# A change to a kernel

A Trainium2 kernel in raw Bass. Each change is traced through the code before it is run; then its result is given, and at the end why.

## The inputs

From the reference program:

~~~python
D_MODEL = 1024
BATCH = 1
SEQ = 512
DEPTH = 2
D_MIX = D_MODEL
CA = D_MIX // 2
A_GROUPS = 8
CONV_WIDTH = 31
CB = D_MIX // 2
GB = 4
DB = CB // GB
CHUNK = 128
N_HEADS = 16
HEAD_DIM = D_MIX // N_HEADS
Q_BLOCK = 128
D_FF = 2816
N_EVEN = (DEPTH + 1) // 2
N_ODD = DEPTH // 2
EPS = 1e-6
kernel_name = "hybrid_conv_gmlp_stickbreaking_macaron"
_drawn_inputs = setup_inputs
def setup_inputs(seed: int = 0) -> dict:
    key = jax.random.key(seed)
    ks = iter(jax.random.split(key, 32))
    f32 = jnp.float32
    def nrm(shape, fan_in):
        return jax.random.normal(next(ks), shape, f32) * (fan_in ** -0.5)
    def gain(shape):
        return 1.0 + 0.02 * jax.random.normal(next(ks), shape, f32)
    def bias(shape, s=0.02):
        return s * jax.random.normal(next(ks), shape, f32)
    return {
        "x": jax.random.normal(next(ks), (BATCH, SEQ, D_MODEL), f32),
        "g_ffn1": gain((DEPTH, D_MODEL)),
        "w_ffn1_gate": nrm((DEPTH, D_MODEL, D_FF), D_MODEL),
        "w_ffn1_up": nrm((DEPTH, D_MODEL, D_FF), D_MODEL),
        "w_ffn1_down": nrm((DEPTH, D_FF, D_MODEL), D_FF),
        "g_mix": gain((DEPTH, D_MODEL)),
        "w_in_ab": nrm((N_EVEN, D_MODEL, 2 * CA + 2 * CB), D_MODEL),
        "conv_w": nrm((N_EVEN, CONV_WIDTH, CA), CONV_WIDTH),
        "conv_b": bias((N_EVEN, CA)),
        "ln_a_g": gain((N_EVEN, CA)),
        "ln_a_b": bias((N_EVEN, CA)),
        "ln_v_g": gain((N_EVEN, GB, DB)),
        "ln_v_b": bias((N_EVEN, GB, DB)),
        "sp_w": nrm((N_EVEN, GB, CHUNK, CHUNK), CHUNK),
        "sp_b": 1.0 + bias((N_EVEN, GB, CHUNK), 0.1),
        "w_out_ab": nrm((N_EVEN, CA + CB, D_MODEL), CA + CB),
        "w_qkv": nrm((N_ODD, D_MODEL, 3 * D_MIX), D_MODEL),
        "w_o": nrm((N_ODD, D_MIX, D_MODEL), D_MIX),
        "g_ffn2": gain((DEPTH, D_MODEL)),
        "w_ffn2_gate": nrm((DEPTH, D_MODEL, D_FF), D_MODEL),
        "w_ffn2_up": nrm((DEPTH, D_MODEL, D_FF), D_MODEL),
        "w_ffn2_down": nrm((DEPTH, D_FF, D_MODEL), D_FF),
        "g_final": gain((D_MODEL,)),
    }
def setup_inputs(seed=0):
    import zlib
    import numpy as np
    out = dict(_drawn_inputs(seed))
    spreads = {}
    factors = {'g_ffn1': 4.817,
     'g_mix': 2.753,
     'conv_b': 3.974,
     'ln_a_g': 7.214,
     'ln_a_b': 7.502,
     'ln_v_g': 7.275,
     'ln_v_b': 7.749,
     'g_ffn2': 6.987,
     'g_final': 2.824}
    for name, (base, spread) in spreads.items():
        noise = np.random.default_rng([zlib.crc32(name.encode()), seed]).standard_normal(out[name].shape)
        drawn = base * np.exp(spread * noise) if base else spread * noise
        out[name] = __import__('jax').numpy.asarray(drawn.astype(out[name].dtype))
    for name, factor in factors.items():
        out[name] = (out[name] * factor).astype(out[name].dtype)
    return out
~~~

## The kernel

This version passes the check below. Parts that the changes do not touch are left out, as marked.

~~~python
from contextlib import ExitStack
import concourse.bass as bass
from concourse import mybir
F32 = mybir.dt.float32
F32R = mybir.dt.float32r
ALU = mybir.AluOpType
ACT = mybir.ActivationFunctionType
AX = mybir.AxisListType
P = 128
S = 512
D = 1024
DT = D // P
TT = S // P
# ... lines 14 to 16 left out
CA = 512
CT = CA // P
TAPS = 31
PAD = TAPS - 1
GB = 4
# ... lines 22 to 27 left out
HF = FT // 2
# ... lines 29 to 41 left out
RING = 4
GROUP = 4
TAIL = 2
RING_AT = [1, 2, 3, 0]
DOWN_AT = [(r + 3) % RING for r in RING_AT]
# ... lines 47 to 53 left out
NORM_CONV, NORM_ATT, NORM_FINAL = 1, 4, 6
Q1B, Q1A, Q2A, Q2B = range(4)
PAIRS = [(0, 2), (2, 3), (3, 4)]
PARTS = 2 * len(PAIRS) + 2
# ... lines 58 to 67 stand in the diff
FIN = [(0, 0, 4), (0, 1, 5), (0, 2, 6), (0, 3, 7), (1, 0, 1), (1, 1, 2), (1, 2, 3), (1, 3, 4)]
EXP_LN_SET = 6
def trunk_kernel(nc, x, g_ffn1, w_ffn1_gate, w_ffn1_up, w_ffn1_down, g_mix, w_in_ab, conv_w, conv_b,
                 ln_a_g, ln_a_b, ln_v_g, ln_v_b, sp_w, sp_b, w_out_ab, w_qkv, w_o, g_ffn2,
                 w_ffn2_gate, w_ffn2_up, w_ffn2_down, g_final, out):
    ctx = ExitStack()
    with ctx:
        def sb(name, shape, dt=F32, scope=ctx):
            return scope.enter_context(nc.sbuf_tensor(name, shape, dt))
        def sem(name):
            return ctx.enter_context(nc.semaphore(name))
# ... lines 79 to 82 left out
        sq = sb("sq", [P, S])
# ... lines 84 to 88 left out
        ones = sb("ones", [P, P])
        neg_ones = sb("neg_ones", [P, P], F32R)
        neg_tri = sb("neg_tri", [P, P], F32R)
        ident = sb("ident", [P, P])
        params = sb("params", [P, PARAM_ROWS])
        taps = sb("taps", [P, TAPS * CT])
        eps_col = sb("eps_col", [P, 1])
        eps_root = sb("eps_root", [P, 1])
        ps = ctx.enter_context(nc.psum_tensor("ps", [P, 8, 512], F32))
# ... lines 98 to 105 left out
            chain = sb("chain", [P, 2, 1024], scope=ffn_scope)
# ... lines 107 to 114 left out
        with ExitStack() as conv_scope:
            a_pad = sb("a_pad", [P, CT, PAD + S], scope=conv_scope)
            y = sb("y", [P, CT, S], scope=conv_scope)
            v_mean = sb("v_mean", [P, TT, GB], scope=conv_scope)
            v_stat = sb("v_stat", [P, TT, GB], scope=conv_scope)
            v_rstd = sb("v_rstd", [P, TT, GB], scope=conv_scope)
            rinv2 = sb("rinv2", [P, TT], scope=conv_scope)
            g_buf = sb("g_buf", [P, 2, S], scope=conv_scope)
            sp_rows = sb("sp_rows", [P, GB, P], scope=conv_scope)
# ... lines 124 to 131 stand in the diff
                diags_early = [sb(f"diags_early_{part}", [P, EARLY, P], F32R, early_scope) for part in ("hi", "lo")]
            u = sb("u", [P, GB, S], scope=conv_scope)
# ... lines 134 to 145 stand in the diff
            qk_lo = sb("qk_lo", [P, 2, 2, S], F32R, att_scope)
            prob = sb("prob", [P, SCORES], scope=att_scope)
            prob_hi = sb("prob_hi", [P, SCORES], F32R, att_scope)
            prob_lo = sb("prob_lo", [P, SCORES], F32R, att_scope)
            keep = sb("keep", [P, SCORES], scope=att_scope)
            keep_hi = sb("keep_hi", [P, SCORES], F32R, att_scope)
            keep_lo = sb("keep_lo", [P, SCORES], F32R, att_scope)
            o_att = sb("o_att", [P, DT, S], scope=att_scope)
# ... lines 154 to 160 left out
        biases_loaded = sem("biases_loaded")
        mixer_params = sem("mixer_params")
# ... lines 163 to 183 left out
        chain_loaded = [sem("chain_loaded0"), sem("chain_loaded1")]
        t1_first_made = sem("t1_first_made")
        t1_made = sem("t1_made")
# ... lines 187 to 215 left out
        taps_hi_made = sem("taps_hi_made")
        taps_lo_made = sem("taps_lo_made")
        diags_made = sem("diags_made")
# ... lines 219 to 223 left out
        late_added = sem("late_added")
        v_scaled = sem("v_scaled")
        v_centred = sem("v_centred")
        v_squared = sem("v_squared")
# ... lines 228 to 234 stand in the diff
        u_scaled = sem("u_scaled")
        mixed = sem("mixed")
        b_made = sem("b_made")
# ... lines 238 to 248 stand in the diff
        a_silu = sem("a_silu")
        a_hi_made = sem("a_hi_made")
        a_lo_made = sem("a_lo_made")
# ... lines 252 to 280 left out
        fin_odd = sem("fin_odd")
        out_stored = sem("out_stored")
        ffn_weights = [(w_ffn1_gate[0], w_ffn1_up[0], w_ffn1_down[0]),
# ... lines 284 to 290 stand in the diff
            return (c + 1) % 2 if c < C_ATT else c % 2
        stage_c = stage[:, :, :].rearrange("p (s a) c -> p s (a c)", s=2)
        w_hi_c = w_hi[:, :, :].rearrange("p (s a) c -> p s (a c)", s=2)
# ... lines 294 to 302 left out
        class Step:
# ... lines 304 to 310 left out
            def first(self):
# ... lines 312 to 327 left out
        def three(pe, to, a_hi, a_lo, b_hi, b_lo, start, stop=False):
            pe.matmul(to, a_hi, b_hi, start=start, stop=False, skip_group_check=True)
            pe.matmul(to, a_hi, b_lo, start=False, stop=False, skip_group_check=True)
            return pe.matmul(to, a_lo, b_hi, start=False, stop=stop, skip_group_check=True)
# ... lines 332 to 339 left out
        def _(sp):
            def free_slot(c):
                if c < 2:
                    sp.wait_ge(item_lo_made, FFN_ITEMS - (2 if c == 0 else 0))
                elif C_ATT <= c < C_ATT + 2:
                    sp.wait_ge(item_lo_made, 3 * FFN_ITEMS)
                else:
                    sp.wait_ge(w_hi_made, c - 1)
                    sp.wait_ge(w_lo_made, c - 1)
            def load(c, first, second):
                for n, src in enumerate((first, second)):
                    k, cols = src.shape[1], src.shape[2]
                    at = n * first.shape[1] * cols
                    sp.dma_start(stage_c[:, slot_of(c), at:at + k * cols].rearrange("p (k f) -> p k f", k=k),
                                 src).then_inc(w_loaded[c % 2], 16)
            def load_block(n, item, step):
                sp.dma_start(stage[:, RAW_OF[item], :].rearrange("p (k f) -> p k f", k=KH),
                             gate_block(n, item, step)).then_inc(raw_loaded[RAW_OF[item]], 16)
            def load_chain(n, step, first=W11):
                sp.dma_start(step.chain().rearrange("p (k f) -> p k f", k=KH),
                             gate_block(n, first, step)).then_inc(chain_loaded[step.f % 2], 16)
            def load_first(n):
                if n == 0:
                    load_block(0, W11, Step(0))
                    load_chain(0, Step(0), T3)
                    for item in (T3, W21, W22):
                        load_block(0, item, Step(0))
                    load_chain(0, Step(1))
# ... lines 368 to 374 stand in the diff
                    sp.wait_ge(suffix_summed, HEADS)
                load_chain(n, Step(0))
                for h, half in enumerate(halves):
                    if n == 1:
                        sp.wait_ge(w_lo_made, C_ATT - 1 + h)
                    elif n == 3:
                        sp.wait_ge(w_lo_made, CHUNKS - 1 + h)
                    elif n == 2:
                        sp.wait_ge(item_lo_made, 2 * FFN_ITEMS - (2 if h == 0 else 0))
# ... lines 384 to 391 left out
            def load_ffn(n):
                lo0 = n * FFN_ITEMS
                for f in range(1, HF):
                    if f > 1:
                        sp.wait_ge(item_lo_made, lo0 + ITEMS * (f - 2) + T4 + 1)
                        load_chain(n, Step(f))
                    for item in (W11, T3, W21, W22):
                        sp.wait_ge(item_lo_made, lo0 + ITEMS * (f - 1) + item + 1)
                        if item == W21:
                            sp.wait_ge(t4_made, n * HF + f)
                        elif item == W22:
                            sp.wait_ge(t2_made, n * HF + f)
                        load_block(n, item, Step(f))
                for e, freed in enumerate((W11, W21, T3, W22)):
                    sp.wait_ge(item_lo_made, lo0 + GATE_ITEMS - ITEMS + freed + 1)
                    if freed == W21:
                        sp.wait_ge(t4_made, (n + 1) * HF)
                    load_rows(n, e)
                for e in range(RING, FT):
                    sp.wait_ge(item_lo_made, lo0 + GATE_ITEMS + e - RING + 1)
                    load_rows(n, e)
            def load_cols(c, w, k0, k1, col0, cols):
                free_slot(c)
                mid = (k0 + k1) // 2
                load(c, rows_of(w, k0, mid, slice(col0, col0 + cols)),
# ... lines 417 to 420 left out
            for t in range(TT):
                sp.dma_start(x_tok[:, t, :], x_dram[:, t, :]).then_inc(x_loaded[t], 16)
            load_first(0)
            load_ffn(0)
            w_in, w_out = w_in_ab[0], w_out_ab[0]
            for i in range(CT):
                load_pair(C_CONV + i, w_in, i * P, CA + i * P)
# ... lines 428 to 435 stand in the diff
                load_pair(C_CONV + 6 + i, w_in, 2 * CA + 2 * i * P, 2 * CA + (2 * i + 1) * P)
            for n in range(4):
                k0 = CT if n < 2 else 0
                load_cols(C_CONV + 8 + n, w_out, k0, k0 + 4, (n % 2) * S, S)
# ... lines 440 to 448 left out
            for n in range(4):
                k0 = 4 * (n // 2)
# ... lines 451 to 453 left out
            for n, (half, t, bank) in enumerate(FIN):
                sp.wait_ge(fin_even if n % 2 == 0 else fin_odd, n // 2 + 1)
                cols = slice(half * 512, (half + 1) * 512)
                sp.dma_start(out_dram[:, t, cols], out_tok[:, t, cols]).then_inc(out_stored, 16)
            sp.wait_ge(out_stored, 16 * len(FIN))
        @block.tensor
        def _(pe):
# ... lines 461 to 471 left out
            def tile(slot, n):
                return w_hi_c[:, slot, n * P:(n + 1) * P], w_lo_c[:, slot, n * P:(n + 1) * P]
# ... lines 474 to 539 left out
            def down_item(n, e, at):
                part, slot = PART_S2 + e % 2, (DOWN_AT[n] + e) % RING
# ... lines 542 to 551 left out
            def ffn(n):
# ... lines 553 to 558 left out
                for e in range(FT - TAIL):
# ... lines 560 to 564 left out
                    first = GROUP * (e // HF)
# ... lines 566 to 588 left out
            def v_chunk(slot, k0, bank0, stop):
                for k in range(4):
                    w_h, w_l = w_hi_c[:, slot, k * 512:(k + 1) * 512], w_lo_c[:, slot, k * 512:(k + 1) * 512]
                    for t in range(TT):
                        mm = three(pe, ps[:, bank0 + t, :], xg_hi[:, k0 + k, t * P:(t + 1) * P],
                                   xg_lo[:, k0 + k, t * P:(t + 1) * P], w_h, w_l,
                                   start=(k0 + k == 0), stop=(k0 + k == DT - 1))
                return mm
            pe.wait_ge(consts_made, 1)
            for t in range(TT):
                pe.wait_ge(x_loaded[t], 16)
                for j in range(DT):
                    mm = pe.transpose(ps[:, (j + GROUP) % DT, t * P:(t + 1) * P], x_tok[:, t, j * P:(j + 1) * P], ident[:, :])
# ... lines 602 to 608 stand in the diff
            pe.wait_ge(turned_out, 1)
            ffn(0)
            c0 = C_CONV
            for i in range(CT):
                pe.wait_ge(w_lo_made, c0 + i + 1)
                if i >= 2:
                    pe.wait_ge(a_val_scaled, i - 1)
                s = i % 2
# ... lines 617 to 623 stand in the diff
            mm.then_inc(turned, 1)
            pe.wait_ge(rms_made, NORM_CONV + 1)
            pe.wait_ge(tok_rms_made, 1)
            pe.wait_ge(w_lo_made, c0 + 5)
            v_chunk(slot_of(c0 + 4), 0, 4, False).then_inc(w_used, 1)
            def convolve_diagonal(bank, diags, first):
                taps = diags[0].shape[1]
                for n in range(taps):
                    k = first + n
                    mm = three(pe, ps[:, bank, :], diags[0][:, n, :], diags[1][:, n, :], a_pad_hi[:, k:k + S],
                               a_pad_lo[:, k:k + S], start=(n == 0), stop=(n == taps - 1))
                mm.then_inc(taps_summed, 1)
            pe.wait_ge(diags_made, 2)
            pe.wait_ge(a_pad_lo_made, 1)
# ... lines 638 to 687 stand in the diff
            c0 = C_ATT
            pe.wait_ge(w_lo_made, c0 + 1)
# ... lines 690 to 750 left out
            def out_tile(q, bank, k_from=0, k_to=4):
                n, k0 = q // 4, 4 * (q // 8)
# ... lines 753 to 815 left out
        def _(act):
            steps = [0]
            def step(ins):
                steps[0] += 1
                ins.then_inc(act_step, 1)
                act.wait_ge(act_step, steps[0])
            def split_static(c):
                act.wait_ge(w_loaded[c % 2], 32 * (c // 2 + 1))
                if c == 0:
                    act.wait_ge(item_used, USED0[1])
                elif c == C_ATT:
                    act.wait_ge(item_used, USED0[3])
                elif c == 1:
                    act.wait_ge(down_summed, DT)
                elif c == C_ATT + 1:
                    act.wait_ge(down_summed, 3 * DT)
                else:
                    act.wait_ge(w_used, c - 1)
                slot = slot_of(c)
                act.activation(w_hi_c[:, slot, :], stage_c[:, slot, :], ACT.Copy).then_inc(w_hi_made, 1)
            def x_tile(n, j, ready):
                act.wait_ge(x_ready, ready)
                act.activation(xg_hi[:, bass.ds(j, 1), :].rearrange("p a s -> p (a s)"),
                               x_res[:, bass.ds(j, 1), :].rearrange("p a s -> p (a s)"), ACT.Copy,
                               scale=params[:, bass.ds(j + GAIN_ROW[n], 1)]).then_inc(xg_hi_made, 1)
            def token_rms(n, bank=6):
                act.wait_ge(ssq_summed, n + 1)
                act.activation(rms[:, :], ps[:, bank, :], ACT.Sqrt, bias=eps_col[:, 0:1], scale=1.0 / D).then_inc(rms_made, 1)
            def token_rms_tok(n, bank=7):
                act.wait_ge(tok_summed, n)
                act.activation(tok_rms[:, :], ps[:, bank, 0:TT], ACT.Sqrt, bias=eps_col[:, 0:1],
                               scale=1.0 / D).then_inc(tok_rms_made, 1)
# ... lines 848 to 1012 left out
            def x_plain(n, group):
                k0, k1 = PAIRS[group]
                for k in range(k0, k1):
# ... lines 1016 to 1021 left out
                    act.activation(x_gain[:, k, Q2A:Q2B + 1, :], x2.rearrange("p (h c) -> p h c", h=2), ACT.Copy,
                                   scale=g2).then_inc(x_scaled, 1)
# ... lines 1024 to 1026 left out
            def x_diffs(n, group):
                k0, k1 = PAIRS[group]
                act.wait_ge(x_sums_made, PARTS * n + 2 * group + 2)
                act.activation(xs_hi[:, PART_S3:PART_S1 + 1, k0:k1, :], x_sums[:, :, k0:k1, :], ACT.Copy).then_inc(xs_hi_made, 1)
            def x_rest(n):
                made = PARTS * n + 2 * len(PAIRS)
                act.wait_ge(x_sums_made, made + 1)
                act.activation(xs_hi[:, PART_S2].rearrange("p k c -> p (k c)"), x_sums[:, 1].rearrange("p k c -> p (k c)"),
                               ACT.Copy).then_inc(xs_hi_made, 1)
                hi(n, Step(0), T2)
                act.wait_ge(x_sums_made, made + 2)
                act.activation(xs_hi[:, PART_S4].rearrange("p k c -> p (k c)"), x_sums[:, 0].rearrange("p k c -> p (k c)"),
                               ACT.Copy).then_inc(xs_hi_made, 1)
# ... lines 1040 to 1063 left out
            def final_tile(j, ready):
                act.wait_ge(ssq_added, ready)
                act.activation(x_res[:, bass.ds(j, 1), :].rearrange("p a s -> p (a s)"),
                               x_res[:, bass.ds(j, 1), :].rearrange("p a s -> p (a s)"), ACT.Copy,
                               scale=params[:, bass.ds(j + GAIN_ROW[NORM_FINAL], 1)]).then_inc(y_fin_made, 1)
            load_params(act, param_vectors[:4], 0, gains_loaded)
            act.wait_ge(consts_made, 2)
            act.activation(eps_root[:, :], eps_col[:, :], ACT.Sqrt)
            act.wait_ge(turned_out, 1)
            act.wait_ge(turned, DT + 1)
            x_early(0)
# ... lines 1075 to 1094 stand in the diff
                           bias=params[:, ROW_CONV_B + PE_TILE:ROW_CONV_B + PE_TILE + 1]).then_inc(taps_copied, 1)
            split_static(c0 + 7)
            for t in range(TT):
                act.wait_ge(v_centred, t + 1)
                for g in range(GB):
                    ins = act.activation(u[:, t, g * P:(g + 1) * P], v_cen[:, t, g, :], ACT.Square,
                                         accum_out=v_stat[:, t, g:g + 1])
                ins.then_inc(v_squared, 1)
            act.wait_ge(v_stat_made, 1)
            act.activation(v_stat[:, :, :], v_stat[:, :, :], ACT.Sqrt, bias=eps_col[:, 0:1], scale=1.0 / P).then_inc(v_std_made, 1)
            act.wait_ge(v_rstd_made, 1)
            for t in range(TT):
# ... lines 1107 to 1120 stand in the diff
                act.activation(v_cen[:, i].rearrange("p g c -> p (g c)"), y[:, i, :], ACT.Square).then_inc(y_squared, 1)
            act.wait_ge(y_var_sum, 1)
            act.activation(rms[:, :], ps[:, 7, :], ACT.Sqrt, bias=eps_col[:, 0:1], scale=1.0 / CA).then_inc(y_std_made, 1)
            for i in range(CT):
                act.wait_ge(y_normed, i + 1)
# ... lines 1126 to 1132 stand in the diff
            ffn(1)
            ffn(2)
            c0 = C_ATT
            split_static(c0 + 1)
            token_rms(NORM_ATT)
            token_rms_tok(2)
            def split_v(half):
                act.wait_ge(tok_rinv_made, 2)
                act.wait_ge(w_used, c0 + 3 + 2 * half)
                for t in range(TT):
                    act.activation(v_hi[:, t, half * 512:(half + 1) * 512], ps[:, 4 - 4 * half + t, :], ACT.Copy,
                                   scale=tok_rinv[:, t:t + 1]).then_inc(v_hi_made, 1)
            def split_proj(n):
                act.wait_ge(proj_scaled, n + 1)
                act.activation(qk_hi[:, (n // 2) % 2, n % 2, :], qk_f[:, :], ACT.Copy).then_inc(proj_hi_made, 1)
# ... lines 1148 to 1150 left out
            def split_out(j):
                act.wait_ge(o_copied, 2 * j + 2)
                act.activation(v_hi[:, :, j * P:(j + 1) * P], o_att[:, j, :].rearrange("p (t c) -> p t c", t=TT),
                               ACT.Copy).then_inc(o_hi_made, 1)
# ... lines 1155 to 1195 left out
            for n in range(1, len(FIN), 2):
                half, t, bank = FIN[n]
                act.wait_ge(fin_turned, n + 1)
                act.activation(out_tok[:, t, half * 512:(half + 1) * 512], ps[:, bank, :], ACT.Copy,
                               scale=tok_rinv[:, t:t + 1]).then_inc(fin_odd, 1)
        @block.vector
        def _(dve):
            steps = [0]
            def step(ins):
                steps[0] += 1
                ins.then_inc(dve_step, 1)
                dve.wait_ge(dve_step, steps[0])
                return ins
            def split_static(c):
                slot = slot_of(c)
                dve.wait_ge(w_hi_made, c + 1)
                dve.tensor_tensor(w_lo_c[:, slot, :], stage_c[:, slot, :], w_hi_c[:, slot, :].bitcast(F32),
                                  ALU.subtract).then_inc(w_lo_made, 1)
# ... lines 1214 to 1319 left out
            def hid_lo(n, e):
                pair, part = e % HF, PART_S2 + e % 2
# ... lines 1322 to 1354 left out
            def x_sum(n, group):
                k0, k1 = PAIRS[group]
# ... lines 1357 to 1363 left out
            def x_plain_low(n, group):
                k0, k1 = PAIRS[group]
# ... lines 1366 to 1368 left out
            def x_diffs_low(n, group):
                k0, k1 = PAIRS[group]
# ... lines 1371 to 1378 left out
            def x_rest(n):
                made = PARTS * n + 2 * len(PAIRS)
# ... lines 1381 to 1455 left out
            last = [0] * CT
            def convolve(n, *tiles):
                for _ in range(n):
                    i = min((i for i in tiles if taken[i] < TAPS), key=lambda i: taken[i])
                    k = taken[i]
                    seen, yi = a_pad[:, i, k:k + S], y[:, i, :]
                    w = taps[:, k * CT + i:k * CT + i + 1]
                    if k:
                        dve.wait_ge(dve_step, last[i])
                        ins = dve.scalar_tensor_tensor(yi, seen, w, yi, ALU.mult, ALU.add)
                    else:
                        ins = dve.tensor_scalar(yi, seen, w, params[:, ROW_CONV_B + i:ROW_CONV_B + i + 1],
                                                ALU.mult, ALU.add)
                    taken[i] += 1
                    if taken[i] == TAPS:
                        ins.then_inc(conv_made, 1)
                    else:
                        steps[0] += 1
                        last[i] = steps[0]
                        ins.then_inc(dve_step, 1)
            def gate_pair(i):
                dve.wait_ge(w_used, c0 + i + 1)
                dve.tensor_tensor(g_buf[:, 0, :], ps[:, 2 * (i % 2) + 1, :], rinv[:, :], ALU.mult).then_inc(a_gate_scaled, 1)
                dve.tensor_tensor(g_buf[:, 1, :], ps[:, 2 * (i % 2), :], rinv[:, :], ALU.mult).then_inc(a_val_scaled, 1)
                dve.wait_ge(a_val_scaled, i + 1)
                dve.wait_ge(a_sigmoid, i + 1)
                ins = dve.tensor_tensor(a_pad[:, i, PAD:PAD + S], g_buf[:, 0, :], g_buf[:, 1, :], ALU.mult)
                if i == PE_TILE:
                    ins.then_inc(a_made, 1)
                else:
                    step(ins)
            def scale_u(g):
                dve.tensor_tensor(u[:, g, :], ps[:, g, :], rinv[:, :], ALU.mult).then_inc(u_scaled, 1)
# ... lines 1489 to 1498 left out
            dve.wait_ge(taps_hi_made, 1)
            dve.tensor_tensor(taps_lo[:, :], taps[:, PE_TILE:TAPS * CT:CT], taps_hi[:, :].bitcast(F32),
                              ALU.subtract).then_inc(taps_lo_made, 1)
# ... lines 1502 to 1507 left out
            dve.tensor_tensor(a_pad_lo[:, :], a_pad[:, PE_TILE, :], a_pad_hi[:, :].bitcast(F32),
                              ALU.subtract).then_inc(a_pad_lo_made, 1)
            split_static(c0 + 5)
            convolve(TAPS_AT[3], 0, 1, 2)
            split_static(c0 + 6)
            convolve(TAPS_AT[4], 0, 1, 2)
            dve.wait_ge(w_used, c0 + 6)
            for t in range(TT):
                sums_v = ps[:, 4 + t, :].rearrange("p (g c) -> p g c", g=GB)
                step(dve.tensor_reduce(v_mean[:, t, :], sums_v, AX.X, ALU.add))
# ... lines 1518 to 1523 stand in the diff
            convolve(TAPS_AT[5], 0, 1, 2)
            dve.wait_ge(v_std_made, 1)
            step(dve.reciprocal(v_rstd[:, :, :], v_stat[:, :, :]))
            dve.tensor_tensor(v_rstd[:, :, :], v_rstd[:, :, :], tok_rinv[:, :].unsqueeze(2).to_broadcast([P, TT, GB]),
                              ALU.mult).then_inc(v_rstd_made, 1)
            dve.wait_ge(w_used, c0 + 7)
# ... lines 1530 to 1562 stand in the diff
            step(dve.reciprocal(g_buf[:, 1, :], rms[:, :]))
            for i in range(CT):
                dve.wait_ge(y_squared, CT)
# ... lines 1566 to 1572 stand in the diff
                    dve.wait_ge(w_used, c0 + 11 + j // 4)
                else:
                    dve.wait_ge(mix_summed, j + 1 - j // 4)
# ... lines 1576 to 1595 left out
            def v_low(half):
                for t in range(TT):
                    dve.wait_ge(v_hi_made, 4 * half + t + 1)
                    cols = slice(half * 512, (half + 1) * 512)
                    dve.scalar_tensor_tensor(v_lo[:, t, cols], ps[:, 4 - 4 * half + t, :], tok_rinv[:, t:t + 1],
                                             v_hi[:, t, cols].bitcast(F32), ALU.mult,
                                             ALU.subtract).then_inc(v_lo_made, 1)
            def scale_proj(n):
# ... lines 1604 to 1609 left out
                dve.scalar_tensor_tensor(qk_f[:, :], ps[:, 2 + n if n < 2 else 6, :], 1.0 if n % 2 else DH ** -0.5, rinv[:, :],
                                         ALU.mult, ALU.mult).then_inc(proj_scaled, 1)
            def proj_low(n):
                dve.wait_ge(proj_scaled, n + 1)
                dve.wait_ge(proj_hi_made, n + 1)
                dve.tensor_tensor(qk_lo[:, (n // 2) % 2, n % 2, :], qk_f[:, :],
                                  qk_hi[:, (n // 2) % 2, n % 2, :].bitcast(F32), ALU.subtract).then_inc(proj_lo_made, 1)
# ... lines 1617 to 1705 left out
        def _(pool):
            steps = [0]
            def step(ins):
                steps[0] += 1
                ins.then_inc(pool_step, 1)
                pool.wait_ge(pool_step, steps[0])
# ... lines 1712 to 1742 left out
            def add_t4(n, step):
                pool.wait_ge(item_lo_made, step.count(ITEMS, n * FFN_ITEMS + T2 + 1))
                pool.wait_ge(raw_loaded[RAW_OF[W21]], step.count(16, raw_count(n, RAW_OF[W21]) + 16))
                pool.tensor_tensor(step.chain(), step.chain(), raw(step, W21), ALU.add).then_inc(t4_made, 1)
            def fold_squares(n):
                pool.wait_ge(x_squared, DT * (n + 1))
                pool.dma_start(hid[:, 0:GROUP, :], hid[:, GROUP:DT, :], accum_op=ALU.add).then_inc(squares_folded, 16)
# ... lines 1750 to 1774 left out
            def mask_diagonals(of, compare, count_sem):
                for b in range(TT):
                    at = KEY_OFF[b]
                    ins = pool.affine_select(out=of[:, at:at + P], in_=of[:, at:at + P], compare_op=compare, fill=0.0,
                                             base=0, pattern=[[1, P]], channel_multiplier=-1)
                ins.then_inc(count_sem, 1)
            step(pool.memset(ident[:, :], 0.0))
            pool.affine_select(out=ident[:, :], in_=ident[:, :], compare_op=ALU.not_equal, fill=1.0, base=0,
                               pattern=[[-1, P]], channel_multiplier=1).then_inc(consts_made, 1)
            load_params(pool, param_vectors[4:], 7 * DT, biases_loaded)
            pool.dma_start(conv_rows[:, :], conv_w[0].rearrange("k (c p) -> (k c) p", p=P)).then_inc(biases_loaded, 16)
            pool.memset(ones[:, :], 1.0)
            pool.memset(eps_col[:, :], EPS)
            step(pool.memset(neg_ones[:, :].bitcast(F32), -1.0))
            pool.affine_select(out=neg_tri[:, :], in_=neg_ones[:, :].bitcast(F32), compare_op=ALU.is_ge, fill=0.0, base=0,
# ... lines 1790 to 1802 stand in the diff
                                         pattern=[[1, P]], channel_multiplier=-1)
# ... lines 1804 to 1834 stand in the diff
            for h in range(HEADS + 1):
                if h < HEADS:
# ... lines 1837 to 1843 left out
_INS = ["x", "g_ffn1", "w_ffn1_gate", "w_ffn1_up", "w_ffn1_down", "g_mix", "w_in_ab", "conv_w", "conv_b", "ln_a_g",
        "ln_a_b", "ln_v_g", "ln_v_b", "sp_w", "sp_b", "w_out_ab", "w_qkv", "w_o", "g_ffn2", "w_ffn2_gate",
        "w_ffn2_up", "w_ffn2_down", "g_final"]
_OUT = ((1, S, D), "float32")
def kernel(**inputs):
# ... lines 1849 to 1858 left out
    shape, dtype = _OUT
# ... lines 1860 to 1863 left out
~~~

## The check

Each version is built for the chip and then run in the instruction-level simulator with its race detector on. The run must end, and the outputs must be finite and agree with the reference within bounds. A version can fail by a data race, a semaphore race, a deadlock, NaN or inf, wrong values, a read of memory that it has not written, or a refusal by the build. The simulator fills memory that was never written with NaN and refuses most reads of bytes that still belong to an earlier tile.

## Change 1, to the kernel above

~~~diff
--- before.py
+++ after.py
@@ -58,10 +58,11 @@
 SQUARED = {NORM_CONV: 0, NORM_ATT: 1, NORM_FINAL: 2}
 GAIN_ROW = [0, 2 * DT, 4 * DT, DT, 3 * DT, 5 * DT, 6 * DT]
 ROW_LN_G, ROW_LN_B, ROW_CONV_B = 7 * DT, 7 * DT + CT, 7 * DT + 2 * CT
-PARAM_ROWS = 7 * DT + 3 * CT
+ROW_LNV_G, ROW_LNV_B = 7 * DT + 3 * CT, 7 * DT + 3 * CT + GB
+PARAM_ROWS = 7 * DT + 3 * CT + 2 * GB
 PE_TILE = CT - 1
 EARLY = 16
-TAPS_AT = [10, 10, 8, 26, 4, 3, 6, 1, 3, 1]
+TAPS_AT = [10, 10, 8, 26, 11, 3, 2, 1]
 KEY_COLS = [S - P * b for b in range(TT)]
 KEY_OFF = [0, 512, 1024, 896]
 SCORES = 1280
@@ -124,8 +125,7 @@
             sp_hi = sb("sp_hi", [P, GB, P], F32R, conv_scope)
             sp_lo = sb("sp_lo", [P, GB, P], F32R, conv_scope)
             sp_bias = sb("sp_bias", [P, GB, P], scope=conv_scope)
-            lnv_g = sb("lnv_g", [P, S], scope=conv_scope)
-            lnv_b = sb("lnv_b", [P, S], scope=conv_scope)
+            sp_shift = sb("sp_shift", [P, GB, P], scope=conv_scope)
             taps_hi = sb("taps_hi", [P, TAPS], F32R, conv_scope)
             taps_lo = sb("taps_lo", [P, TAPS], F32R, conv_scope)
             with ExitStack() as early_scope:
@@ -134,12 +134,14 @@
             v_cen = sb("v_cen", [P, TT, GB, P], scope=conv_scope)
             v_n_hi = sb("v_n_hi", [P, TT, S], F32R, conv_scope)
             v_n_lo = sb("v_n_lo", [P, TT, S], F32R, conv_scope)
+            b_hi = sb("b_hi", [P, GB, S], F32R, conv_scope)
+            b_lo = sb("b_lo", [P, GB, S], F32R, conv_scope)
             with ExitStack() as late_scope:
                 a_pad_hi = sb("a_pad_hi", [P, PAD + S], F32R, late_scope)
                 a_pad_lo = sb("a_pad_lo", [P, PAD + S], F32R, late_scope)
                 diags_late = [sb(f"diags_late_{part}", [P, TAPS - EARLY, P], F32R, late_scope) for part in ("hi", "lo")]
-            ab_hi = sb("ab_hi", [P, 2 * CT, S], F32R, conv_scope)
-            ab_lo = sb("ab_lo", [P, 2 * CT, S], F32R, conv_scope)
+            a_hi = sb("a_hi", [P, CT, S], F32R, conv_scope)
+            a_lo = sb("a_lo", [P, CT, S], F32R, conv_scope)
         with ExitStack() as att_scope:
             qk_f = sb("qk_f", [P, S], scope=att_scope)
             qk_hi = sb("qk_hi", [P, 2, 2, S], F32R, att_scope)
@@ -228,7 +230,8 @@
         v_stat_made = sem("v_stat_made")
         v_std_made = sem("v_std_made")
         v_rstd_made = sem("v_rstd_made")
-        v_normed = sem("v_normed")
+        sp_summed = sem("sp_summed")
+        sp_shift_made = sem("sp_shift_made")
         v_n_hi_made = sem("v_n_hi_made")
         v_n_lo_made = sem("v_n_lo_made")
         sp_ready = sem("sp_ready")
@@ -238,11 +241,9 @@
         b_hi_made = sem("b_hi_made")
         b_lo_made = sem("b_lo_made")
         conv_made = sem("conv_made")
-        ysum_made = sem("ysum_made")
         y_mean_sum = sem("y_mean_sum")
         y_centred = sem("y_centred")
         y_squared = sem("y_squared")
-        ysq_sum_made = sem("ysq_sum_made")
         y_var_sum = sem("y_var_sum")
         y_std_made = sem("y_std_made")
         y_normed = sem("y_normed")
@@ -284,7 +285,7 @@
                        (w_ffn2_gate[0], w_ffn2_up[0], w_ffn2_down[0]),
                        (w_ffn1_gate[1], w_ffn1_up[1], w_ffn1_down[1]),
                        (w_ffn2_gate[1], w_ffn2_up[1], w_ffn2_down[1])]
-        param_vectors = [g_ffn1, g_mix, g_ffn2, g_final.rearrange("(a d) -> a d", a=1), ln_a_g, ln_a_b, conv_b]
+        param_vectors = [g_ffn1, g_mix, g_ffn2, g_final.rearrange("(a d) -> a d", a=1), ln_a_g, ln_a_b, conv_b, ln_v_g[0], ln_v_b[0]]
         x_dram = x.rearrange("b (t p) d -> p (b t) d", p=P)
         out_dram = out.rearrange("b (t p) d -> p (b t) d", p=P)
         def slot_of(c):
@@ -368,7 +369,7 @@
                     return
                 halves = ((W11, W21), (T3, W22)) if n == 3 else ((T3, W22), (W11, W21))
                 if n == 1:
-                    sp.wait_ge(ysq_sum_made, 1)
+                    sp.wait_ge(y_var_sum, 1)
                 elif n == 2:
                     sp.wait_ge(item_lo_made, FFN_ITEMS + GATE_ITEMS)
                 elif n == 3:
@@ -428,8 +429,6 @@
             sp.wait_ge(down_summed, DT)
             sp.dma_start(sp_rows[:, :, :], sp_w[0].rearrange("g t s -> t g s")).then_inc(mixer_params, 16)
             sp.dma_start(sp_bias[:, :, :], sp_b[0].partition_broadcast(P)).then_inc(mixer_params, 16)
-            sp.dma_start(lnv_g[:, :], ln_v_g[0].rearrange("g d -> (g d)").partition_broadcast(P)).then_inc(mixer_params, 16)
-            sp.dma_start(lnv_b[:, :], ln_v_b[0].rearrange("g d -> (g d)").partition_broadcast(P)).then_inc(mixer_params, 16)
             for kh in range(2):
                 load_cols(C_CONV + 4 + kh, w_in, 4 * kh, 4 * kh + 4, 3 * CA, CA)
             for i in range(2):
@@ -602,7 +601,7 @@
                     if t == TT - 1:
                         mm.then_inc(turned, 1)
             pe.wait_ge(gains_loaded, 16 * 4)
-            pe.wait_ge(biases_loaded, 16 * 4)
+            pe.wait_ge(biases_loaded, 16 * 6)
             pe.wait_ge(x_ready, 1)
             pe.transpose(ps[:, GROUP, 0:PARAM_ROWS], param_rows[:, :], ident[0:PARAM_ROWS, 0:PARAM_ROWS])
             pe.transpose(ps[:, GROUP, P:P + TAPS * CT], conv_rows[:, :], ident[0:TAPS * CT, 0:TAPS * CT]).then_inc(turned, 1)
@@ -617,7 +616,7 @@
                 first = i == 0
                 pair_chunk(slot_of(c0 + i), (2 * s, 2 * s + 1), NORM_CONV if first else None, first,
                            NORM_CONV if first else None)
-            pe.wait_ge(mixer_params, 16 * 4)
+            pe.wait_ge(mixer_params, 16 * 2)
             pe.wait_ge(a_val_scaled, 3)
             for g in range(GB):
                 mm = pe.transpose(ps[:, 0, g * P:(g + 1) * P], sp_rows[:, g, :], ident[:, :])
@@ -638,50 +637,60 @@
             convolve_diagonal(1, diags_early, 0)
             pe.wait_ge(w_lo_made, c0 + 6)
             v_chunk(slot_of(c0 + 5), 4, 4, True).then_inc(w_used, 1)
+            pe.wait_ge(sp_ready, 1)
+            pe.matmul(ps[:, 2, :], ones[:, :], sp_rows[:, :, :].rearrange("p g t -> p (g t)"), start=True,
+                      stop=True).then_inc(sp_summed, 1)
             pe.wait_ge(a_val_scaled, CT)
             pe.wait_ge(taps_copied, 1)
             pe.wait_ge(turned_out, 2)
             for i in range(2):
                 pe.wait_ge(w_lo_made, c0 + 7 + i)
+                if i == 1:
+                    pe.wait_ge(sp_shift_made, 1)
                 pair_chunk(slot_of(c0 + 6 + i), (2 * i, 2 * i + 1))
             pe.wait_ge(v_centred, TT)
-            pe.wait_ge(diags_made, 4)
-            convolve_diagonal(7, diags_late, EARLY)
-            pe.wait_ge(sp_ready, 1)
             for g in range(GB):
-                if g == 3:
-                    pe.wait_ge(late_added, 1)
                 for t in range(TT):
                     pe.wait_ge(v_n_lo_made, t + 1)
                     mm = three(pe, ps[:, 4 + g, t * P:(t + 1) * P], v_n_hi[:, t, g * P:(g + 1) * P],
                                v_n_lo[:, t, g * P:(g + 1) * P], sp_hi[:, g, :], sp_lo[:, g, :], start=True, stop=True)
                 mm.then_inc(mixed, 1)
+            pe.wait_ge(u_scaled, GB)
+            pe.wait_ge(diags_made, 4)
+            convolve_diagonal(3, diags_late, EARLY)
+            def sum_rows(tile_of, made):
+                for n, i in enumerate((PE_TILE, 0, 1, 2)):
+                    made(n)
+                    mm = pe.matmul(ps[:, 7, :], ones[:, :], tile_of(i), start=(n == 0), stop=(n == CT - 1))
+                return mm
             for n in range(4):
                 pe.wait_ge(w_lo_made, c0 + 9 + n)
                 for m in range(4):
                     j = 4 * (n % 2) + m
-                    if n == 0:
+                    if n == 0 and m < 3:
                         pe.wait_ge(u_scaled, m + 1)
+                    elif n == 0:
+                        pe.wait_ge(late_added, 1)
+                    elif n == 1 and m == 0:
+                        pe.wait_ge(b_made, GB)
+                        sum_rows(lambda i: y[:, i, :], lambda k: pe.wait_ge(conv_made, k) if k else pe.wait_ge(late_added, 1)).then_inc(y_mean_sum, 1)
                     elif n == 1 and m == 2:
                         pe.wait_ge(y_centred, CT)
+                        sum_rows(lambda i: v_cen[:, i].rearrange("p g c -> p (g c)"),
+                                 lambda k: pe.wait_ge(y_squared, CT)).then_inc(y_var_sum, 1)
                     elif n == 1 and m == 3:
                         pe.wait_ge(y_std_made, 1)
                     for k in range(4):
-                        src = k + (CT if n < 2 else 0)
                         if n < 2:
                             pe.wait_ge(b_lo_made, k + 1)
+                            hi_part, lo_part = b_hi[:, k, :], b_lo[:, k, :]
                         else:
                             pe.wait_ge(a_lo_made, k + 1)
-                        mm = three(pe, ps[:, j, :], *tile(slot_of(c0 + 8 + n), 4 * k + m), ab_hi[:, src, :], ab_lo[:, src, :],
+                            hi_part, lo_part = a_hi[:, k, :], a_lo[:, k, :]
+                        mm = three(pe, ps[:, j, :], *tile(slot_of(c0 + 8 + n), 4 * k + m), hi_part, lo_part,
                                    start=(n < 2 and k == 0), stop=(n >= 2 and k == 3))
                     if n >= 2 and m < 3:
                         mm.then_inc(mix_summed, 1)
-                    if n == 1 and m == 0:
-                        pe.wait_ge(ysum_made, 1)
-                        pe.matmul(ps[:, 6, :], ones[:, :], sq[:, :], start=True, stop=True).then_inc(y_mean_sum, 1)
-                    if n == 1 and m == 2:
-                        pe.wait_ge(ysq_sum_made, 1)
-                        pe.matmul(ps[:, 7, :], ones[:, :], sq[:, :], start=True, stop=True).then_inc(y_var_sum, 1)
                 mm.then_inc(w_used, 1)
             ffn(1)
             ffn(2)
@@ -1075,20 +1084,36 @@
             x_late(0)
             ffn(0)
             c0 = C_CONV
-            for i in range(CT):
-                split_static(c0 + i + 1)
-                if i == 0:
-                    token_rms(NORM_CONV)
-                    token_rms_tok(1)
+            def sigmoid(i):
                 act.wait_ge(a_gate_scaled, i + 1)
                 act.activation(g_buf[:, 0, :], g_buf[:, 0, :], ACT.Sigmoid).then_inc(a_sigmoid, 1)
-                if i == 1:
-                    act.activation(taps_hi[:, :], taps[:, PE_TILE:TAPS * CT:CT], ACT.Copy).then_inc(taps_hi_made, 1)
+            def diagonals(diag, part, k0, first, last):
+                for k in range(first, last):
+                    ins = act.activation(diag[:, k, :], ident[:, :], ACT.Copy, scale=part[:, k0 + k:k0 + k + 1].bitcast(F32))
+                return ins
+            split_static(c0 + 1)
+            token_rms(NORM_CONV)
+            token_rms_tok(1)
+            sigmoid(0)
+            split_static(c0 + 2)
+            sigmoid(1)
+            act.activation(taps_hi[:, :], taps[:, PE_TILE:TAPS * CT:CT], ACT.Copy).then_inc(taps_hi_made, 1)
+            split_static(c0 + 3)
+            act.wait_ge(taps_hi_made, 1)
+            diagonals(diags_early[0], taps_hi, 0, 0, EARLY).then_inc(diags_made, 1)
+            split_static(c0 + 4)
+            act.wait_ge(taps_lo_made, 1)
+            diagonals(diags_early[1], taps_lo, 0, 0, EARLY // 2)
+            sigmoid(2)
+            diagonals(diags_early[1], taps_lo, 0, EARLY // 2, EARLY).then_inc(diags_made, 1)
+            sigmoid(3)
             act.wait_ge(a_made, 1)
             act.activation(a_pad_hi[:, :], a_pad[:, PE_TILE, :], ACT.Copy).then_inc(a_pad_hi_made, 1)
             split_static(c0 + 5)
             act.wait_ge(turned, DT + 2)
             act.activation(sp_rows[:, :, :], ps[:, 0, :].rearrange("p (g t) -> p g t", g=GB), ACT.Copy).then_inc(turned_out, 1)
+            diagonals(diags_late[0], taps_hi, EARLY, 0, TAPS - EARLY).then_inc(diags_made, 1)
+            diagonals(diags_late[1], taps_lo, EARLY, 0, TAPS - EARLY).then_inc(diags_made, 1)
             split_static(c0 + 6)
             act.wait_ge(taps_summed, 1)
             act.activation(y[:, PE_TILE, :], ps[:, 1, :], ACT.Identity,
@@ -1107,14 +1132,14 @@
                 for g in range(GB):
                     ins = act.activation(v_cen[:, t, g, :], v_cen[:, t, g, :], ACT.Copy, scale=v_rstd[:, t, g:g + 1])
                 ins.then_inc(v_scaled, 1)
+            for t in range(TT):
+                act.wait_ge(v_scaled, t + 1)
+                act.activation(v_n_hi[:, t, :], v_cen[:, t].rearrange("p g c -> p (g c)"), ACT.Copy).then_inc(v_n_hi_made, 1)
             split_static(c0 + 8)
-            for t in range(TT):
-                act.wait_ge(v_normed, t + 1)
-                act.activation(v_n_hi[:, t, :], v_cen[:, t].rearrange("p g c -> p (g c)"), ACT.Copy).then_inc(v_n_hi_made, 1)
             split_static(c0 + 9)
             for g in range(GB):
                 act.wait_ge(b_made, g + 1)
-                act.activation(ab_hi[:, CT + g, :], u[:, g, :], ACT.Copy).then_inc(b_hi_made, 1)
+                act.activation(b_hi[:, g, :], u[:, g, :], ACT.Copy).then_inc(b_hi_made, 1)
             split_static(c0 + 10)
             for i in range(CT):
                 act.wait_ge(y_centred, i + 1)
@@ -1126,7 +1151,7 @@
                 act.activation(y[:, i, :], y[:, i, :], ACT.Silu, scale=params[:, ROW_LN_G + i:ROW_LN_G + i + 1],
                                bias=params[:, ROW_LN_B + i:ROW_LN_B + i + 1]).then_inc(a_silu, 1)
                 act.wait_ge(a_silu, i + 1)
-                act.activation(ab_hi[:, i, :], y[:, i, :], ACT.Copy).then_inc(a_hi_made, 1)
+                act.activation(a_hi[:, i, :], y[:, i, :], ACT.Copy).then_inc(a_hi_made, 1)
             split_static(c0 + 11)
             x_early(1)
             x_late(1)
@@ -1518,6 +1543,12 @@
                 dve.scalar_tensor_tensor(v_cen[:, t], v_mean[:, t, :].unsqueeze(2).to_broadcast([P, GB, P]), -1.0 / P,
                                          sums_v, ALU.mult, ALU.add).then_inc(v_centred, 1)
             split_static(c0 + 7)
+            dve.wait_ge(sp_summed, 1)
+            dve.wait_ge(mixer_params, 16 * 2)
+            for g in range(GB):
+                ins = dve.scalar_tensor_tensor(sp_shift[:, g, :], ps[:, 2, g * P:(g + 1) * P],
+                                               params[:, ROW_LNV_B + g:ROW_LNV_B + g + 1], sp_bias[:, g, :], ALU.mult, ALU.add)
+            ins.then_inc(sp_shift_made, 1)
             dve.wait_ge(v_squared, TT)
             dve.tensor_tensor(v_stat[:, :, :], v_stat[:, :, :], rinv2[:, :].unsqueeze(2).to_broadcast([P, TT, GB]),
                               ALU.mult).then_inc(v_stat_made, 1)
@@ -1530,33 +1561,40 @@
             scale_u(0)
             scale_u(1)
             convolve(TAPS_AT[6], 0, 1, 2)
-            split_static(c0 + 8)
             for t in range(TT):
                 convolve(TAPS_AT[7], 0, 1, 2)
                 dve.wait_ge(v_n_hi_made, t + 1)
                 dve.tensor_tensor(v_n_lo[:, t, :], v_cen[:, t].rearrange("p g c -> p (g c)"),
                                   v_n_hi[:, t, :].bitcast(F32), ALU.subtract).then_inc(v_n_lo_made, 1)
+            split_static(c0 + 8)
             dve.wait_ge(w_used, c0 + 8)
             scale_u(2)
             scale_u(3)
+            dve.wait_ge(u_scaled, GB)
+            dve.wait_ge(sp_shift_made, 1)
+            def b_low(g):
+                dve.wait_ge(b_hi_made, g + 1)
+                dve.tensor_tensor(b_lo[:, g, :], u[:, g, :], b_hi[:, g, :].bitcast(F32), ALU.subtract).then_inc(b_lo_made, 1)
+            for g in range(GB):
+                dve.wait_ge(mixed, g + 1)
+                step(dve.scalar_tensor_tensor(v_cen[:, g].rearrange("p g c -> p (g c)").rearrange("p (t c) -> p t c", t=TT),
+                                              ps[:, 4 + g, :].rearrange("p (t c) -> p t c", t=TT),
+                                              params[:, ROW_LNV_G + g:ROW_LNV_G + g + 1],
+                                              sp_shift[:, g, :].unsqueeze(1).to_broadcast([P, TT, P]), ALU.mult, ALU.add))
+                dve.tensor_tensor(u[:, g, :], u[:, g, :], v_cen[:, g].rearrange("p g c -> p (g c)"),
+                                  ALU.mult).then_inc(b_made, 1)
+                if g:
+                    b_low(g - 1)
+            b_low(GB - 1)
             split_static(c0 + 9)
-            convolve(TAPS_AT[8], 0, 1, 2)
             dve.wait_ge(taps_summed, 2)
             dve.wait_ge(taps_copied, 1)
-            dve.tensor_tensor(y[:, PE_TILE, :], ps[:, 7, :], y[:, PE_TILE, :], ALU.add).then_inc(late_added, 1)
-            convolve(TAPS_AT[9], 0, 1, 2)
-            dve.wait_ge(u_scaled, GB)
-            for g in range(GB):
-                dve.wait_ge(mixed, g + 1)
-                step(dve.tensor_tensor(v_cen[:, g].rearrange("p g c -> p (g c)").rearrange("p (t c) -> p t c", t=TT),
-                                       ps[:, 4 + g, :].rearrange("p (t c) -> p t c", t=TT),
-                                       sp_bias[:, g, :].unsqueeze(1).to_broadcast([P, TT, P]), ALU.add))
-                dve.tensor_tensor(u[:, g, :], u[:, g, :], v_cen[:, g].rearrange("p g c -> p (g c)"),
-                                  ALU.mult).then_inc(b_made, 1)
+            dve.tensor_tensor(y[:, PE_TILE, :], ps[:, 3, :], y[:, PE_TILE, :], ALU.add).then_inc(late_added, 1)
             convolve(TAPS * PE_TILE - sum(taken), 0, 1, 2)
             dve.wait_ge(y_mean_sum, 1)
+            dve.wait_ge(late_added, 1)
             for i in range(CT):
-                dve.scalar_tensor_tensor(y[:, i, :], ps[:, 6, :], -1.0 / CA, y[:, i, :], ALU.mult,
+                dve.scalar_tensor_tensor(y[:, i, :], ps[:, 7, :], -1.0 / CA, y[:, i, :], ALU.mult,
                                          ALU.add).then_inc(y_centred, 1)
             split_static(c0 + 10)
             dve.wait_ge(y_std_made, 1)
@@ -1566,7 +1604,7 @@
                 dve.tensor_tensor(y[:, i, :], y[:, i, :], g_buf[:, 1, :], ALU.mult).then_inc(y_normed, 1)
             for i in range(CT):
                 dve.wait_ge(a_hi_made, i + 1)
-                dve.tensor_tensor(ab_lo[:, i, :], y[:, i, :], ab_hi[:, i, :].bitcast(F32), ALU.subtract).then_inc(a_lo_made, 1)
+                dve.tensor_tensor(a_lo[:, i, :], y[:, i, :], a_hi[:, i, :].bitcast(F32), ALU.subtract).then_inc(a_lo_made, 1)
             split_static(c0 + 11)
             for j in range(DT):
                 if j % 4 == 3:
@@ -1790,13 +1828,6 @@
                                pattern=[[-1, P]], channel_multiplier=1).then_inc(consts_made, 1)
             add_first(0)
             ffn(0)
-            pool.wait_ge(taps_lo_made, 1)
-            for diags, k0 in ((diags_early, 0), (diags_late, EARLY)):
-                for diag, part in zip(diags, (taps_hi, taps_lo)):
-                    n = diag.shape[1]
-                    pool.affine_select(out=diag[:, :, :], in_=part[:, k0:k0 + n].unsqueeze(2).to_broadcast([P, n, P]),
-                                       compare_op=ALU.is_equal, fill=0.0, base=0, pattern=[[0, n], [-1, P]],
-                                       channel_multiplier=1).then_inc(diags_made, 1)
             pool.wait_ge(turned_out, 2)
             for g in range(GB):
                 ins = pool.affine_select(out=sp_rows[:, g, :], in_=sp_rows[:, g, :], compare_op=ALU.is_ge, fill=0.0, base=0,
@@ -1804,31 +1835,6 @@
             step(ins)
             step(pool.tensor_copy(sp_hi[:, :, :], sp_rows[:, :, :]))
             pool.tensor_tensor(sp_lo[:, :, :], sp_rows[:, :, :], sp_hi[:, :, :].bitcast(F32), ALU.subtract).then_inc(sp_ready, 1)
-            for t in range(TT):
-                pool.wait_ge(v_scaled, t + 1)
-                if t == 0:
-                    pool.wait_ge(mixer_params, 16 * 4)
-                vt = v_cen[:, t].rearrange("p g c -> p (g c)")
-                step(pool.tensor_tensor(vt, vt, lnv_g[:, :], ALU.mult))
-                pool.tensor_tensor(vt, vt, lnv_b[:, :], ALU.add).then_inc(v_normed, 1)
-            for g in range(GB):
-                pool.wait_ge(b_hi_made, g + 1)
-                pool.tensor_tensor(ab_lo[:, CT + g, :], u[:, g, :], ab_hi[:, CT + g, :].bitcast(F32),
-                                   ALU.subtract).then_inc(b_lo_made, 1)
-            pool.wait_ge(late_added, 1)
-            pool.wait_ge(conv_made, 1)
-            step(pool.tensor_tensor(sq[:, :], y[:, PE_TILE, :], y[:, 0, :], ALU.add))
-            pool.wait_ge(conv_made, 2)
-            step(pool.tensor_tensor(sq[:, :], sq[:, :], y[:, 1, :], ALU.add))
-            pool.wait_ge(conv_made, 3)
-            pool.tensor_tensor(sq[:, :], sq[:, :], y[:, 2, :], ALU.add).then_inc(ysum_made, 1)
-            ysq = [v_cen[:, i].rearrange("p g c -> p (g c)") for i in range(CT)]
-            pool.wait_ge(y_squared, 2)
-            step(pool.tensor_tensor(sq[:, :], ysq[0], ysq[1], ALU.add))
-            pool.wait_ge(y_squared, 3)
-            step(pool.tensor_tensor(sq[:, :], sq[:, :], ysq[2], ALU.add))
-            pool.wait_ge(y_squared, 4)
-            pool.tensor_tensor(sq[:, :], sq[:, :], ysq[3], ALU.add).then_inc(ysq_sum_made, 1)
             add_first(1)
             ffn(1)
             ffn(2)
~~~

### Trace

1. Hunks in order.
- Constants: `PARAM_ROWS` 68 → 76; new `ROW_LNV_G` = 68, `ROW_LNV_B` = 72; `TAPS_AT` has 8 entries.
- SBUF: `lnv_g`, `lnv_b` go and `sp_shift` comes. `ab_hi/lo` split into `b_hi/lo` (before `late_scope`) and `a_hi/lo` (after it).
- Semaphores: `v_normed`, `ysum_made`, `ysq_sum_made` go; `sp_summed`, `sp_shift_made` come.
- SP: two DMAs go; `load_first(1)` waits on `y_var_sum`. `biases_loaded` 6×16, `mixer_params` 2×16.
- PE: row sums of `sp_rows` into bank 2, late taps from bank 7 to bank 3, `sum_rows` twice into bank 7.
- ACT: builds the diagonals; `v_n_hi` moves ahead of `split_static(c0 + 8)`.
- DVE: `sp_shift`, gain in the mixing step, `b_low`, reordered splits. Pool: diagonals, gain/bias, `b_lo` and y sums removed.

2. Parameters. Rows from 56: ln_a_g 4, ln_a_b 4, conv_b 4, then `ln_v_g[0]` at 68 and `ln_v_b[0]` at 72, total 76. The transpose fills columns 0:76 of its bank, below P=128 where the taps start. Formerly three vectors plus `conv_rows` gave 4×16; five plus one give 6×16. The body of `load_params` is left out; a [4,128] vector has the same rank as [2,1024] and consists of whole 128-rows.

3. Algebra. Output of `three(... v_n_hi[:, t, g*P..], ..., sp_hi[:, g, :])` has channel on partitions and token on the free axis. sum_s (v·γ[d]+β[d])·sp[s,t] + sp_b[t] = γ·mix + β·rowsum[t] + sp_b[t]. The ones-matmul over the masked, transposed `sp_rows` gives rowsum[t] on every partition, 512 fp32 columns, one bank. `sp_shift` is rowsum·β + `sp_bias`. Values agree.

4. Bank 2 at `sp_summed`: could DVE still be reading it from pair 3 (s=1, banks 2, 3), since the matmul stands before `pe.wait_ge(a_val_scaled, CT)`? PE already waited `a_pad_lo_made`, which follows `a_pad_hi_made`, which follows `a_made`, issued after DVE's wait `a_val_scaled` 4. Ordered. `sp_rows` is read after `sp_ready`, behind both Pool steps. Pair i=1 rewrites bank 2 after `sp_shift_made`; pair i=0 uses banks 0, 1.

5. Do `mixer_params` waits still meet? Two DMAs, 32 in total; both waiters ask for 32, the full sum, so partial increments cannot satisfy them.

6. Diagonals on ACT. Each k: ident times a [P,1] scalar, into F32R. `taps_hi_made` is awaited on the same engine, `taps_lo_made` before the lo part, and ident came under `consts_made` 2. Counts 1,2 early and 3,4 late match PE's waits 2 and 4. The ACT copy of a diagonal of already-rounded values keeps them.

7. Deadlock question: ACT waits `taps_lo_made` before `sigmoid(2)`. If DVE ran `gate_pair(2)` before making `taps_lo`, it would hang. The DVE lines 1489 to 1498 and 1502 to 1507 are left out. `taps_hi` follows `sigmoid(1)` in both versions; no printed line puts `gate_pair(2)` first. Undecided by print, so no finding rests on it.

8. Memory under the diagonals: early ones are 2×16×512 = 16384 bytes, the same as `u` + `v_cen` (8192 each). `v_cen` is written after `w_used` c0+6, which PE raises after the early convolution; `u` is written after `v_centred`. Underneath lies FFN space: ACT passed `down_summed` DT, `ssq_summed` and `tok_summed` before any diagonal. Late diagonals lie under `a_hi/a_lo`; `a_hi` is written after `y_centred`, after `late_added`, after `taps_summed` 2. `b_hi/b_lo` are outside that overlay, which matters because they are now written around the late convolution.

9. Space: b 16384 + max(19696, 16384) = 36080 against 32768, +3312; minus 4096 plus 2048, plus 32 for params: +1296 bytes, perhaps 32 more elsewhere. The full total cannot be formed because declarations are left out.

10. `v_cen` chain. ACT scales, then `v_n_hi` waits its own `v_scaled`; DVE makes `v_n_lo` after `v_n_hi_made`. PE mixing waits `v_n_lo_made`; DVE overwrites `v_cen[:, g]` after `mixed`. PSUM banks 4..7 were read before `v_centred` TT. The one PSUM operand of the new `scalar_tensor_tensor` is legal, and its result is stepped before the multiply. `b_low(g)` waits `b_hi_made`, itself behind `b_made`.

11. Late taps, bank 3: PE waits `u_scaled` 4 first. DVE adds it after `taps_summed` 2, and n=0, m=3 waits `late_added`. Banks 0..2 are covered by `u_scaled`.

12. Bank 7. Mixed g=3 is read before `b_made` 4; PE waits that, then sums y: tile 3 after `late_added`, tiles 0,1,2 after `conv_made` 1,2,3. Convolution counts: 10+10+8+26+11+3+2+4 = 70, rest 23; least-taken-first levels the three tiles, so they end in order 0,1,2. DVE reads the mean; PE waits `y_centred` 4 and `y_squared` 4 and overwrites with `start` true. ACT reads the variance; j=7 waits `y_std_made`. No other group is open in bank 7.

13. Circular waits in the tail. ACT splits 8 and 9 need `w_used` c0+7 and c0+8; DVE makes `v_n_lo`, split 8, u 2..3. PE then mixes, then late taps. DVE's b loop needs `b_hi`, which ACT issues after split 9: loaded once `w_lo_made` is c0+8, already met. DVE split 9 then `late_added`, freeing n=0, m=3. n=1 needs `w_lo_made` c0+10, met; ACT split 10 needs `w_used` c0+9, from n=0. `y_squared` needs no later split. n=2 needs DVE split 10, after centring, which needs nothing of n=2. It closes.

14. `load_first(1)`: after `y_var_sum` the DMA writes `chain`, over conv space. PE has finished reading `v_cen`, and `u` was finished by `b_lo_made` 4. `b_hi/b_lo` are still read for j=6 and j=7. Whether `chain` or other FFN buffers meet `b_*` or `a_*` depends on declarations left out; `b_hi` starts 2048 bytes lower than `ab_hi` did, and `a_lo` ends lower than `ab_lo` did. No printed line shows a collision.

15. Weighing: values, semaphore counts and PSUM reuse close in the printed lines. The riskiest new access is the `sum_rows` use of bank 7, closed by `b_made` GB, `y_centred` CT and `y_std_made`. Residual doubt is on unseen layout and the `gate_pair(2)` order. The forecast is that the version should pass.

Verdict before the run: it passes the check (chance of passing: 77 in 100).

### Result

The version passed the check. It also gave the right result on a Trainium2 chip.

## Why change 1 passed

A near version failed with a data race:

~~~text
RaceCondition: Single-core race (core 0)
WRITE(v_cen) without proper synchronization with prior op WRITE(chain) that updates t1_made to 176, but this WRITE only waited on t1_made >= 160. The prior op is SDMA packets on SWDGE queue 0 (qPoolDynamic) engines 0,1,2,3,4,5,6,7,8,9,10,11,12,13,14,15 (#28 on engine 0).
Prior Instruction I-14539 :  PL DMACopy wait:S[chain_loaded0]>=112 out=[dt.float32@chain_set:[[2048, 128], [256, 4], [1, 256]]] in=[dt.float32@in_w_ffn2_gate_dram_set:[[2816, 128], [720896, 4], [1, 256]]] queue=qPoolDynamic mode=Copy oob_is_err=True cce_op=AluOpType.add single_packet=False ant_dge_precooked=False  update:S[t1_made]+=16
[cut]
~~~

From that version to this one:

~~~diff
--- before.py
+++ after.py
@@ -370,5 +370,5 @@
                 halves = ((W11, W21), (T3, W22)) if n == 3 else ((T3, W22), (W11, W21))
                 if n == 1:
-                    sp.wait_ge(mixed, GB)
+                    sp.wait_ge(y_var_sum, 1)
                 elif n == 2:
                     sp.wait_ge(item_lo_made, FFN_ITEMS + GATE_ITEMS)
~~~

The easiest place to break is the reuse of convolution memory by the next feed-forward phase. `load_first(1)` issues `load_chain(n, Step(0))` behind one wait, and Pool then adds into `chain` by an accumulating DMA. The message shows that DMA racing with `WRITE(v_cen)`, so `chain` and `v_cen` share bytes in the layout.

This version waits `y_var_sum` 1. PE raises it on the second `sum_rows`, which waits `y_squared` CT and reads `v_cen`. By then DVE's `v_cen` writes, ACT's `ACT.Square` writes and PE's read are finished.

The near version waited `mixed`, GB. That marks only the end of PE's mixing. DVE still writes `v_cen[:, g]` after `mixed`, and ACT squares into it later. The prior op waits `chain_loaded0` 112, the seventh load of that slot. It reads `w_ffn2_gate` and raises `t1_made` to 176, so it belongs to the second feed-forward. The `v_cen` writer had waited only for 160. The writer is cut from the message, but the code leaves ACT's square: before `load_first(1)` SP's load of chunk 11 waits `w_lo_made` 10, which DVE raises in `split_static(c0 + 9)`, after its mixing steps.

The kernel before the change had `ysq_sum_made`, raised by Pool after its last read of the squares. Rule, from the code and the message: bytes reused by another engine, or by another engine's DMA, need a signal that follows their last write and read.

The trace in hindsight. The forecast was right. Step 14 decided it: it placed the `chain` load after `y_var_sum` and noted that PE had then finished reading `v_cen`. It did not trace the DVE and ACT writes behind that signal, and step 15 named bank 7 as the riskiest access instead.

Step 12 is false: "10+10+8+26+11+3+2+4 = 70, rest 23". The sum is 74 and the rest 19, if each of the first entries is used once, which left-out lines decide. The final `convolve(TAPS * PE_TILE - sum(taken), ...)` makes up any remainder, so the conclusion stands.

Steps 7, 9 and 14 met left-out lines. The pass settles the `gate_pair(2)` order, the space, and, for the simulator's race detector, the unseen overlays.

To carry over. When a change replaces the semaphore that guards a load into memory shared by two phases, list every engine's later writes and reads of the old buffers and check that the new signal follows the last of them, not merely the last matmul that used them as input.
